# A change to a kernel

A Trainium2 kernel in raw Bass. Each change is traced through the code before it is run; then its result is given, and at the end why.

## The inputs

From the reference program:

~~~python
D_MODEL = 1024
BATCH = 1
SEQ = 256
DEPTH = 1
D_MIX = D_MODEL
D_CONV = D_MIX // 2
D_RET = D_MIX - D_CONV
N_RET_HEADS = 4
RET_HEAD_DIM = D_RET // N_RET_HEADS
CONV_WIDTH = 31
CHUNK = 128
D_FF = ((8 * D_MODEL // 3 + 255) // 256) * 256
D_PLE = 256
ROPE_BASE = 10000.0
EPS = 1e-6
D_IN = 2 * D_CONV + 4 * D_RET
DEPTH_2 = 2
GRID_W = 64
CTX_LEN = 256
N_MIXERS = 2
HEAD_DIM = 64
DA_HEADS = D_MODEL // (2 * HEAD_DIM)
NA_HEADS = D_MODEL // HEAD_DIM
NA_WIN_ROWS = 8
NA_WIN_COLS = 16
D_FF_2 = ((8 * D_MODEL + 3 * 256 - 1) // (3 * 256)) * 256
ROPE_THETA = 10000.0
Q_BLOCK = 128
_drawn_inputs = setup_inputs
def setup_inputs(seed=0):
    out = dict(first_inputs(seed))
    for name, value in second_inputs(seed + 1).items():
        if name != "x":
            out[name + "_2"] = value
    return out
def setup_inputs(seed=0):
    import zlib
    import numpy as np
    out = dict(_drawn_inputs(seed))
    spreads = {}
    factors = {'mix_pre_norm': 4.377,
     'conv_dw_b': 4.599,
     'conv_ln_w': 8.0,
     'conv_ln_b': 8.0,
     'mix_post_norm': 7.416,
     'ffn_pre_norm': 7.502,
     'ffn_post_norm': 8.0,
     'ple_post_norm': 8.0,
     'ada_b_2': 4.408,
     'norm_mix_2': 8.0,
     'norm_ffn_2': 5.067,
     'da_lambda_q1_2': 7.526,
     'da_lambda_k1_2': 8.0,
     'da_subln_2': 8.0,
     'na_rpb_2': 200.0,
     'norm_final_2': 23.274}
    for name, (base, spread) in spreads.items():
        noise = np.random.default_rng([zlib.crc32(name.encode()), seed]).standard_normal(out[name].shape)
        drawn = base * np.exp(spread * noise) if base else spread * noise
        out[name] = __import__('jax').numpy.asarray(drawn.astype(out[name].dtype))
    for name, factor in factors.items():
        out[name] = (out[name] * factor).astype(out[name].dtype)
    return out
~~~

## The kernel

This version passes the check below. Parts that the changes do not touch are left out, as marked.

~~~python
from contextlib import ExitStack
import numpy as np
import concourse.bass as bass
from concourse import mybir
F32 = mybir.dt.float32
F32R = mybir.dt.float32r
BF16 = mybir.dt.bfloat16
ALU = mybir.AluOpType
ACT = mybir.ActivationFunctionType
AX_X = mybir.AxisListType.X
P = 128
D = 1024
KT = D // P
SEQ = 256
NT = 2 * SEQ
# ... lines 16 to 18 left out
HALF = 4
UNIT = HALF * 256
SLOTS = 4
CONV_W = 31
CONV_T = 4
RET_H = 4
DA_H = 8
# ... lines 26 to 32 stand in the diff
    def __init__(self, name, step0, steps, pair0):
        self.name, self.step0, self.steps, self.pair0 = name, step0, steps, pair0
        self.per_pair = 3 if name.startswith("dn") else 1
        self.body = 1 if name == "pp" else 2 * self.per_pair
        self.iters = steps // self.body
        self.pairs = 4 if name == "pp" else steps // self.per_pair
def plan():
    out, step, pair = {}, 0, 0
    for name, steps in PHASES:
# ... lines 42 to 45 left out
PH, STEPS = plan()
UNITS = 2 * STEPS
XL_COUNT = {"m0": 6 * KT, "f0": 8 * KT, "m1": 10 * KT, "f1": 11 * KT}
SUMMED = {"post1": "out", "fpost1": "dn", "ple1": "pg", "f0": "wo0", "m1": "dn0", "f1": "wo1", "final": "dn1"}
NORMS = ["pre1", "post1", "fpre1", "fpost1", "ple1", "m0", "f0", "m1", "f1", "final"]
PCOLS = [("mix_pre", KT), ("mix_post", KT), ("ffn_pre", KT), ("ffn_post", KT), ("ple_post", KT), ("final", KT),
         ("n_mix", 2 * KT), ("n_ffn", 2 * KT), ("ada_b", 96), ("conv_w", CONV_T * CONV_W), ("conv_b", CONV_T),
         ("ln_w", CONV_T), ("ln_b", CONV_T), ("subln", 1), ("lam", 256)]
PAT = {}
_at = 0
for _n, _w in PCOLS:
    PAT[_n] = (_at, _w)
    _at += _w
# ... lines 59 to 76 stand in the diff
        def S(name):
            if name not in sems:
                sems[name] = ctx.enter_context(nc.semaphore(name))
            return sems[name]
        base = nc.sbuf_base
        base = (base + 31) // 32 * 32
# ... lines 83 to 94 left out
        class Region:
            def __init__(self, offset, size):
                self.o, self.end = offset, offset + size
            def take(self, name, shape, dt=F32):
                o = self.o
                self.o = (o + 4 * int(np.prod(shape[1:])) + 31) // 32 * 32
                assert self.o <= self.end, (name, self.o - self.end)
                return at(name, shape, o, dt)
        h = sb("h", [P, KT, NT])
        xs_at = cursor[0]
        xh = sb("xh", [P, KT, NT], F32R)
# ... lines 106 to 113 left out
        ones = sb("ones", [P, P])
# ... lines 115 to 117 left out
        lam4 = sb("lam4", [P, 8])
# ... lines 119 to 121 left out
        BIG = 4 * FT * NT * 2
        assert big_at + BIG <= base + arena_bytes, big_at + BIG - base - arena_bytes
        sq = at("sq", [P, KT, NT], xs_at)
        fh = {SEQ: at("fh1", [P, FT, SEQ], big_at, F32R), NT: at("fh2", [P, FT, NT], big_at, F32R)}
        fl = {SEQ: at("fl1", [P, FT, SEQ], big_at + 4 * FT * SEQ, F32R),
              NT: at("fl2", [P, FT, NT], big_at + 4 * FT * NT, F32R)}
# ... lines 128 to 134 stand in the diff
        sw = r.take("sw", [P, 8, SEQ])
        st = r.take("st", [P, RET_H, 384])
        on = r.take("on", [P, 2, RET_H, P])
        dt_ = r.take("dt_", [P, RET_H, 384])
        rcs = r.take("rcs", [P, 2, SEQ])
        ssq = r.take("ssq", [P, 8])
# ... lines 141 to 144 left out
        mix = at("mix", [P, KT, SEQ], y_at)
# ... lines 146 to 174 left out
        ps = ctx.enter_context(nc.psum_tensor("ps", [P, 8, 512], F32))
        def par_ap(name, a=0, n=None):
            o, w = PAT[name]
            n = w - a if n is None else n
            return prm[:, o + a:o + a + n]
# ... lines 180 to 184 left out
        bank_free = S("bank_free")
        def par_ap(name, a=0, n=None):
            o, w = PAT[name]
            n = w - a if n is None else n
            return prm[:, o + a:o + a + n]
        def run(eng, ph, body, peel=0):
            if ph.iters - peel > 1:
                with eng.Fori(0, ph.iters - peel) as i:
                    body(i)
            elif ph.iters - peel == 1:
                body(0)
            for i in range(ph.iters - peel, ph.iters):
                body(i)
        def pair_done(eng, ph, i, pair):
            eng.wait_ge(units_done, i * (2 * ph.body) + (2 * ph.step0 + 2 * ph.per_pair * (pair + 1) + SLOTS))
        def steps(eng, iters, per, depth, step):
# ... lines 201 to 214 left out
        def settled(eng):
            eng.wait_ge(S("x_in"), 16)
        class Link:
# ... lines 218 to 223 left out
            def steps(self, iters, per, depth, links, step):
# ... lines 225 to 232 left out
                        self.n, self.off = self.n0 + links * (iters - 1), 0
                steps(self.eng, iters, per, depth, counted)
        block = ctx.enter_context(nc.Block())
        @block.sync
        def _(sp):
            def load(u_, slot):
# ... lines 239 to 245 stand in the diff
                sp.dma_start(ada[:, s % slots, :], wada[i * n + (a0 + s), :, :]).then_inc(ada_landed[s % slots], 16)
# ... lines 247 to 260 stand in the diff
            sp.dma_start(dt_[:], tab_ret[:, 0:RET_H * 384].rearrange("p (a b) -> p a b", a=RET_H))\
# ... lines 262 to 269 stand in the diff
                stream(2 * PH[name].step0, at_, name)
            stream(at_, UNITS)
            sp.wait_ge(S("final_ready"), KT)
            sp.dma_start(out, y[:, :, 0:SEQ]).then_inc(S("stored"), 16)
            sp.wait_ge(S("stored"), 16)
        @block.gpsimd
        def _(pool):
            def low(u_, slot):
                pool.wait_ge(hi_ready, u_ + 1)
                nc.gpsimd.tensor_tensor(wl[:, slot, :, :], raw[:, slot, :, :], wh[:, slot, :, :].bitcast(F32),
                                        ALU.subtract).then_inc(lo_ready, 1)
            pool.sem_inc(lo_ready, SLOTS)
            nc.gpsimd.memset(eps[:], EPS).then_inc(S("consts"), 1)
            nc.gpsimd.memset(ones[:], 1.0).then_inc(S("consts"), 1)
            def lows(u0, u1):
                with pool.Fori(0, (u1 - u0) // SLOTS) as i:
                    for s in range(SLOTS):
                        low(i * SLOTS + (u0 + s), (u0 + s) % SLOTS)
# ... lines 288 to 294 stand in the diff
            with pool.Fori(0, DA_H // 2) as i:
                for hh in range(2):
                    pool.wait_ge(S("s_ready"), i * 6 + (3 * hh + 3))
                    hd = bass.ds(i * 2 + hh, 1)
                    nc.gpsimd.tensor_tensor(rtmp[:, hh, :, :], sww[:, :, hd, :].rearrange("p m a b -> p m (a b)"),
                                            rope[:, 1:2, :].to_broadcast([P, 2, SEQ]), ALU.mult)
                    nc.gpsimd.tensor_tensor(qkr[:, hh, :, 0:SEQ], qk[:, :, hd, 0:SEQ].rearrange("p m a b -> p m (a b)"),
                                            rope[:, 0:1, :].to_broadcast([P, 2, SEQ]), ALU.mult).then_inc(S("rope_mul"), 1)
# ... lines 303 to 307 left out
            pool.wait_ge(bank_free, PH["wo1"].pair0 + 2)
# ... lines 309 to 316 left out
        def _(act):
            def high(u_, n, slot):
                act.wait_ge(landed[slot], n * 16)
                act.wait_ge(units_done, u_ + 1)
                nc.scalar.activation(wh[:, slot, :, :], raw[:, slot, :, :], ACT.Copy).then_inc(hi_ready, 1)
            def high_step(ph, i, j):
                for half in range(2):
                    c = 2 * (ph.step0 + j + 1) + half
                    if isinstance(i, int) and c + 2 * ph.body * i >= UNITS:
                        return
                    high(i * (2 * ph.body) + c, i * (2 * ph.body // SLOTS) + (c // SLOTS + 1), c % SLOTS)
            def stream_only(ph, peel=0):
                def body(i):
                    for j in range(ph.body):
                        high_step(ph, i, j)
                run(act, ph, body, peel)
            def preload(func):
                nc.scalar.activation(idle[:], eps[:], func)
            def root(name, n):
                preload(ACT.Sqrt)
                act.wait_ge(S("sum_ready"), NORMS.index(name) + 1)
                nc.scalar.activation(rstd[:, 0:n], ps[:, 4, 0:n], ACT.Sqrt, scale=1.0 / D, bias=eps[:, 0:1])\
                    .then_inc(S("root_ready"), 1)
            def norm(name, src, n, h_count=None):
                for k in range(KT):
                    if h_count is not None:
                        act.wait_ge(S("h_ready"), h_count + k + 1)
                    nc.scalar.activation(sq[:, k, 0:n], src[:, k, 0:n], ACT.Square).then_inc(S("sq_ready"), 1)
                root(name, n)
            def split(sem, count0, src, n, scale=None):
                for k in range(KT):
                    act.wait_ge(S(sem), count0 + k + 1)
                    nc.scalar.activation(xh[:, k, 0:n], src[:, k, 0:n], ACT.Copy,
                                         scale=1.0 if scale is None else scale[:, k:k + 1]).then_inc(S("xh_ready"), 1)
            def split_shifted(count0, l, shift, n):
                for k in range(KT):
                    act.wait_ge(S("xr_ready"), count0 + k + 1)
                    for c in range(n // SEQ):
                        t = slice(c * SEQ, c * SEQ + SEQ)
# ... lines 356 to 395 stand in the diff
            split("xr_ready", KT, y, SEQ, par_ap("ffn_pre"))
            def gate_up(ph, n, f0):
                def body(i):
                    for j in range(2):
                        high_step(ph, i, j)
                        pair_done(act, ph, i, j)
                        act.wait_ge(S("f_lo"), i * 2 + (f0 + j + 1))
                        nc.scalar.activation(sil[:, j, 0:n], ps[:, 2 * j, 0:n], ACT.Silu).then_inc(S("silu_ready"), 1)
                        act.wait_ge(bank_free, i * 2 + (ph.pair0 + j + 3))
                        settled(act)
                        nc.scalar.activation(fh[n][:, i * 2 + j, :], ft[:, j, 0:n], ACT.Copy).then_inc(S("f_hi"), 1)
# ... lines 407 to 410 left out
            act.wait_ge(bank_free, PH["pp"].pair0 + 2)
# ... lines 412 to 414 left out
            nc.scalar.activation(pth[:], ptf[:], ACT.Copy).then_inc(S("p_hi"), 1)
            high_step(PH["pp"], 0, 0)
            split("h_ready", KT, h, SEQ)
            def gate_e(i):
                ph = PH["pg"]
                for j in range(2):
                    high_step(ph, i, j)
                    pair_done(act, ph, i, j)
                    act.wait_ge(bank_free, i * 2 + (ph.pair0 + j + 1))
                    nc.scalar.activation(sil[:, j, :].rearrange("p (a b) -> p a b", a=2),
                                         ps[:, 2 * j:2 * j + 2, 0:SEQ], ACT.Sigmoid).then_inc(S("sigm_ready"), 1)
            preload(ACT.Sigmoid)
            run(act, PH["pg"], gate_e)
            root("ple1", SEQ)
            act.wait_ge(S("h_ready"), 3 * KT)
# ... lines 430 to 435 stand in the diff
                split_shifted((2 + 2 * l) * KT, l, 0, NT)
                stream_only(PH[f"q{l}"])
                if l == 1:
                    act.wait_ge(S("xl_ready"), XL_COUNT["m1"])
                    act.dma_start(mask[:], tab_mask).then_inc(S("mask_in"), 16)
                    for t in range(2):
                        for rr in range(2):
                            row0 = 2 * t + rr
                            for kr in range(4):
                                src = bass.AP(rpb.tensor, (kr + 7 - row0) * 31 + 15 - 63, [[1, 64], [15 * 31, NA_H], [1, 64]])
# ... lines 446 to 448 left out
                if l == 0:
                    act.wait_ge(bank_free, PH["v0"].pair0 + 2)
                    for b in range(4):
                        src, dst = slice(32 * b, 32 * b + 32), slice(32 * (b ^ 1), 32 * (b ^ 1) + 32)
                        for m in range(2):
                            act.dma_start(sww[dst, m, :, :], qk[src, m, :, 0:SEQ]).then_inc(S("swap_in"), 16)
# ... lines 455 to 533 left out
        def _(pe):
# ... lines 535 to 544 left out
            def features(ph, n, a=xh, b=xl, ktiles=KT, fresh=None):
                def body(i):
                    for j in range(ph.body):
                        pair = j // ph.per_pair
                        if j % ph.per_pair == 0:
                            banks_ready(ph, i, pair)
                        for half in range(2):
                            slot = unit_ready(ph, i, j, half)
                            k0 = 2 * HALF * (j % ph.per_pair) + HALF * half
                            for o in range(2):
                                c = slice(o * P, o * P + P)
                                for kk in range(min(HALF, ktiles - k0)):
                                    k = k0 + kk
                                    if fresh and o == 0 and pair == 0:
                                        sem, n0, each = fresh
                                        pe.wait_ge(S(sem), n0 + each * (k + 1))
                                    mm = three(ps[:, 2 * pair + o, 0:n], wh[:, slot, kk, c], wl[:, slot, kk, c],
                                               a[:, k, 0:n], b[:, k, 0:n], k == 0, k == ktiles - 1)
                            mm.then_inc(units_done, 1)
                run(pe, ph, body)
            def tokens(ph, tiles):
                def body(i):
                    for j in range(2):
                        banks_ready(ph, i, j)
                        for half in range(2):
                            slot = unit_ready(ph, i, j, half)
                            for t in range(tiles):
                                o = ps[:, 2 * j + t // 2, (t % 2) * 256:(t % 2) * 256 + 256]
                                for kk in range(HALF):
# ... lines 574 to 578 left out
                                    mm = nc.tensor.matmul(o, xa, wl[:, slot, kk, :], start=False, stop=s1_,
# ... lines 580 to 582 left out
            def norm_sum(name, n):
# ... lines 584 to 586 left out
                if name in SUMMED:
                    pe.wait_ge(S("acc_ready"), 5 * list(SUMMED).index(name) + 5)
                    for k in range(2):
                        mm = nc.tensor.matmul(ps[:, 4, 0:n], ones[:], square_sums(name, n)[1][:, k, :], start=k == 0, stop=k == 1)
                else:
                    tiles = sum(KT for other in NORMS[:m] if other not in SUMMED)
                    for k in range(KT):
                        pe.wait_ge(S("sq_ready"), tiles + k + 1)
                        mm = nc.tensor.matmul(ps[:, 4, 0:n], ones[:], sq[:, k, 0:n], start=k == 0, stop=k == KT - 1)
                mm.then_inc(S("sum_ready"), 1)
            pe.sem_inc(units_done, SLOTS)
            for name, n in (("s_ready", 6), ("pt_psum", 2), ("pv_done", 2), ("ns_ready", 8),
                            ("npt_psum", 2), ("npv_done", 2)):
                pe.sem_inc(S(name), n)
# ... lines 601 to 618 stand in the diff
                nc.tensor.matmul(ps[:, 2, c], st[:, hd, 0:P], vb[:, 0, c], start=True, stop=True)
# ... lines 620 to 639 stand in the diff
            features(PH["gu"], SEQ, fresh=("xl_ready", 2 * KT, 1))
            features(PH["dn"], SEQ, fh[SEQ], fl[SEQ], FT, fresh=("f_lo", 2, 1))
            norm_sum("fpost1", SEQ)
            ph = PH["pp"]
            pe.wait_ge(S("p_lo"), 1)
            slots = [unit_ready(ph, 0, 0, half) for half in range(2)]
            flat = [(wh[:, s, :, :].rearrange("p a b -> p (a b)"), wl[:, s, :, :].rearrange("p a b -> p (a b)")) for s in slots]
            for pair in range(4):
                pe.wait_ge(bank_free, ph.pair0 + pair + 1)
                for o in range(2 * pair, 2 * pair + 2):
                    for k in range(2):
                        mm = three(ps[:, 2 * (pair % 2) + o % 2, 0:SEQ], flat[k][0][:, o * P:o * P + P],
                                   flat[k][1][:, o * P:o * P + P], pth[:, k, :], ptl[:, k, :], k == 0, k == 1)
                if pair < 3:
                    mm.then_inc(S("pp_ready"), 1)
            mm.then_inc(units_done, 2)
            features(PH["pg"], SEQ, fresh=("xl_ready", 3 * KT, 1))
            norm_sum("ple1", SEQ)
            for l in range(2):
# ... lines 659 to 664 left out
                if l == 0:
                    def scores(v, hh, k3, q):
                        pe.wait_ge(S("e_ready"), v * 4 + 4)
                        for m in range(2):
                            rows = slice(64 * m, 64 * m + 64)
                            if k3 < 2:
                                mm = nc.tensor.matmul(ps[:, 2 * q + m, :], qkr[rows, hh, 0, k3 * P:k3 * P + P],
                                                      qkr[rows, hh, 1, :], start=True, stop=True)
                            else:
                                for t in range(2):
                                    mm = nc.tensor.matmul(ps[:, 2 * q + m, t * 256:t * 256 + 256],
# ... lines 676 to 713 left out
                else:
# ... lines 715 to 720 left out
                    def nvalues(v, tile, hh, q):
                        pe.wait_ge(S("npt_ready"), v + 3)
                        pe.wait_ge(S("no_taken"), v + 1)
                        for c in range(4):
                            mm = nc.tensor.matmul(ps[:, 6 + q, 0:64], pt1[:, q, c, :],
# ... lines 726 to 742 left out
                    for t in range(2):
                        for b in range(2):
                            for hd in range(4):
                                c = (4 * b + hd) * P
                                mm = nc.tensor.transpose(ps[:, b + 2 * t, hd * P:hd * P + P], o1[:, t, c:c + P], ident[:])
                            mm.then_inc(S("no_t"), 1)
# ... lines 749 to 755 left out
        def _(dve):
            link = Link(dve, "dve_link")
# ... lines 758 to 760 left out
                dve.sem_inc(S(name), n)
            V.memset(up[:, :, 0:CONV_W - 1], 0.0)
            dve.wait_ge(S("prm_in"), 16)
            for m in range(2):
                V.tensor_tensor(y[:, m, 0:64], par_ap("lam", 128 * m, 64), par_ap("lam", 128 * m + 64, 64), ALU.mult)\
# ... lines 766 to 774 stand in the diff
                link(V.reciprocal(rstd[:, 0:n], rstd[:, 0:n]))
            def lagged(first, then, lag):
                for k in range(KT + lag):
                    if k < KT:
                        first(k)
                    if k >= lag:
                        then(k - lag)
            def scale_in(src, n, gain):
                def scaled(k):
                    V.tensor_tensor(y[:, k, 0:n], src[:, k, 0:n], rstd[:, 0:n], ALU.mult).then_inc(S("xr_ready"), 1)
                def low(k):
                    xh_count[0] += 1
                    dve.wait_ge(S("xh_ready"), xh_count[0])
                    V.scalar_tensor_tensor(xl[:, k, 0:n], y[:, k, 0:n], gain[:, k:k + 1], xh[:, k, 0:n].bitcast(F32),
                                           ALU.mult, ALU.subtract).then_inc(S("xl_ready"), 1)
                lagged(scaled, low, 2)
            def modulate(l, w, n):
                parts = [slice(c * SEQ, c * SEQ + SEQ) for c in range(n // SEQ)]
                def scaled(k):
# ... lines 794 to 796 left out
                    ins.then_inc(S("xr_ready"), 1)
                def low(k):
                    for c, t in enumerate(parts):
                        xh_count[0] += 1
                        dve.wait_ge(S("xh_ready"), xh_count[0])
                        V.scalar_tensor_tensor(xl[:, k, t], y[:, k, t], mod[:, l, 24 * w + k, c:c + 1],
                                               xh[:, k, t].bitcast(F32), ALU.add, ALU.subtract).then_inc(S("xl_ready"), 1)
                lagged(scaled, low, 2)
# ... lines 805 to 811 stand in the diff
                                i * (16 * 2 * per // slots) + 16 * (slot_tenants(ph.name, s % slots) + s // slots + 1))
                    for c in range(2):
                        dve.wait_ge(ada_used, i * (2 * per) + (a0 + s + ADA_SLOTS))
                        ins = V.scalar_tensor_tensor(unread[:, c, :], ada[:, s % slots, :], 1.0, csb[:, c, :],
                                                     ALU.mult, ALU.mult,
                                                     accum_out=mod[:, l, bass.ds(i * (2 * per) + (first + s), 1), c])
                    ins.then_inc(ada_used, 1)
            def modulation(l):
                dve.wait_ge(ada_used, (l + 1) * ADA_UNITS + ADA_SLOTS)
# ... lines 821 to 823 left out
                for w, name in enumerate(("n_mix", "n_ffn")):
                    V.scalar_tensor_tensor(gsc[:, l, w, :, :], mod[:, l, 8 + 24 * w:16 + 24 * w, :], 1.0,
                                           par_ap(name, l * KT, KT).unsqueeze(2).to_broadcast([P, KT, 2]),
                                           ALU.add, ALU.mult).then_inc(S("gsc_ready"), 1)
# ... lines 828 to 834 left out
            def add_normed(src, gain):
# ... lines 836 to 838 left out
                def add(k):
# ... lines 840 to 857 left out
            def take(ph, n, dst, falling=False, norm=None):
                def body(i):
                    for j in range(2):
                        condition(ph, i, j)
                        pair_done(dve, ph, i, j)
                        src, to = ps[:, 2 * j:2 * j + 2, 0:n], dst[:, bass.ds(i * 4 + 2 * j, 2), 0:n]
                        if falling:
                            src = src.rearrange("p a (r c) -> p a r c", c=64)[:, :, :, ::-1]
                            to = to.rearrange("p a (r c) -> p a r c", c=64)
                        V.tensor_scalar(to, src, 1.0, None, ALU.mult).then_inc(bank_free, 1)
                        add_squares(norm, n, ph, i, j, to)
                clear_sums(norm, n)
                run(dve, ph, body)
            def take_tokens(ph, tiles, dst):
                def body(i):
                    for j in range(2):
                        condition(ph, i, j)
                        pair_done(dve, ph, i, j)
                        V.tensor_scalar(dst[:, :, bass.ds(i * 512 + 256 * j, 256)],
                                        ps[:, 2 * j:2 * j + tiles // 2, :].rearrange("p a (b c) -> p (a b) c", b=2),
                                        1.0, None, ALU.mult).then_inc(bank_free, 1)
                run(dve, ph, body)
            def take_gated(ph, n, l, w, norm):
                def body(i):
                    for j in range(2):
# ... lines 883 to 890 left out
                        ins.then_inc(bank_free, 1)
# ... lines 892 to 894 left out
            def gate_up(ph, n, f0):
                def body(i):
                    for j in range(2):
                        condition(ph, i, j)
                        dve.wait_ge(S("f_lo"), i * 2 + (f0 + j + 1))
                        dve.wait_ge(S("silu_ready"), i * 2 + (f0 + j + 1))
                        V.tensor_tensor(ft[:, j, 0:n], sil[:, j, 0:n], ps[:, 2 * j + 1, 0:n], ALU.mult).then_inc(bank_free, 1)
                        dve.wait_ge(S("f_hi"), i * 2 + (f0 + j + 1))
                        f1 = bass.ds(i * 2 + j, 1)
                        V.tensor_tensor(fl[n][:, f1, :].rearrange("p a b -> p (a b)"), ft[:, j, 0:n],
# ... lines 905 to 932 stand in the diff
            cw0 = PAT["conv_w"][0]
            with dve.Fori(1, CONV_W) as i:
                for c in range(CONV_T):
                    dve.wait_ge(S("conv_tap"), i * CONV_T + (c - CONV_T + 1))
# ... lines 937 to 955 stand in the diff
            add_normed(y, par_ap("mix_post"))
            recip("fpre1", SEQ)
            scale_in(h, SEQ, par_ap("ffn_pre"))
            gate_up(PH["gu"], SEQ, 0)
            take(PH["dn"], SEQ, y, norm="fpost1")
# ... lines 961 to 963 left out
            V.tensor_tensor(ptl[:], ptf[:], pth[:].bitcast(F32), ALU.subtract).then_inc(S("p_lo"), 1)
            low_of(h, SEQ)
            ph = PH["pp"]
            for pair in range(4):
                if pair < 3:
                    dve.wait_ge(S("pp_ready"), pair + 1)
                else:
                    dve.wait_ge(units_done, 2 * ph.step0 + 2 + SLOTS)
                b = 2 * (pair % 2)
                V.tensor_copy(ppo[:, 2 * pair:2 * pair + 2, :], ps[:, b:b + 2, 0:SEQ]).then_inc(bank_free, 1)
# ... lines 974 to 979 stand in the diff
                    add_squares("ple1", SEQ, ph, i, j, pp2)
            clear_sums("ple1", SEQ)
            run(dve, PH["pg"], gated_e)
            recip("ple1", SEQ)
            add_normed(ppo, par_ap("ple_post"))
            for l in range(2):
# ... lines 986 to 989 left out
                if l == 0:
# ... lines 991 to 993 left out
                    dve.wait_ge(bank_free, PH["wo0"].pair0 + 2)
                    def maxima(v, q, k3, r6):
                        dve.wait_ge(S("s_ready"), v + 7)
                        src = ps[:, 2 * q:2 * q + 2, :]
# ... lines 998 to 1006 left out
                    def combine(v, q, k3, r6):
                        dve.wait_ge(S("e_ready"), v * 4 + 12)
                        tiles = 1 if k3 < 2 else 2
# ... lines 1010 to 1104 left out
def shape_tables():
# ... lines 1106 to 1110 left out
    for hd in range(RET_H):
# ... lines 1112 to 1122 left out
    half = np.concatenate([ar, ac, ar, ac])
# ... lines 1124 to 1132 left out
def axial_order():
    one = np.concatenate([np.arange(0, 16), np.arange(32, 48), np.arange(16, 32), np.arange(48, 64)])
    return (np.arange(0, D, 64)[:, None] + one[None, :]).ravel()
def kernel(**inputs):
    import concourse.bacc as _bacc
    from concourse.bass_utils import run_bass_kernel_spmd as _run
# ... lines 1139 to 1145 stand in the diff
    for l in range(2):
        qkv = g["da_wqkv_2" if l == 0 else "na_wqkv_2"][0]
        q, k, v = qkv[:, :D], qkv[:, D:2 * D], qkv[:, 2 * D:]
        if l == 0:
            q, k = q[:, axial_order()], k[:, axial_order()]
        parts += [tiles_of(q), tiles_of(k), tiles_of(v), tiles_of(g["da_wo_2" if l == 0 else "na_wo_2"][0])]
        gu = g["ffn_w_gate_up_2"][l]
# ... lines 1153 to 1168 left out
    xin = feature_tiles(np.concatenate([g["x"][0], g["ctx_2"][0]], axis=0))
# ... lines 1170 to 1181 left out
~~~

## The check

Each version is built for the chip and then run in the instruction-level simulator with its race detector on. The run must end, and the outputs must be finite and agree with the reference within bounds. A version can fail by a data race, a semaphore race, a deadlock, NaN or inf, wrong values, a read of memory that it has not written, or a refusal by the build. The simulator fills memory that was never written with NaN and refuses most reads of bytes that still belong to an earlier tile.

## Change 1, to the kernel above

~~~diff
--- before.py
+++ after.py
@@ -26,7 +26,7 @@
 NA_H = 16
 LAM_INIT = 0.2
 NEG = -1.0e37
-PHASES = [("in_f", 10), ("in_v", 2), ("out", 4), ("gu", 22), ("dn", 12), ("pp", 1), ("pg", 4)]
+PHASES = [("in_u", 4), ("in_f", 6), ("in_v", 2), ("out", 4), ("gu", 22), ("dn", 12), ("pp", 1), ("pg", 4)]
 for _l in range(2):
     PHASES += [(f"q{_l}", 4), (f"k{_l}", 4), (f"v{_l}", 4), (f"wo{_l}", 4), (f"gu{_l}", 22), (f"dn{_l}", 12)]
 class Phase:
@@ -59,18 +59,18 @@
 NPAR = _at
 ADA_UNITS = 6 * D // P
 ADA_SLOTS = 4
-ADA_WOVEN = {}
-_at = 0
-for _n, _per, _slots in (("in_f", 1, 2), ("gu", 1, 2), ("dn", 4, 4), ("q0", 4, 4), ("k0", 4, 4), ("v0", 4, 4)):
-    ADA_WOVEN[_n] = (_per, _slots, _at)
+ADA_WOVEN = {"in_u": (1, 2, 0, 2)}
+_at = 2
+for _n, _per, _slots in (("out", 2, 4), ("gu", 1, 2), ("dn", 4, 4), ("pg", 2, 4), ("q0", 4, 4), ("k0", 3, 3), ("v0", 3, 3)):
+    ADA_WOVEN[_n] = (_per, _slots, _at, _per * PH[_n].pairs)
     _at += _per * PH[_n].pairs
-assert _at == 2 * ADA_UNITS and ADA_WOVEN["q0"][2] == ADA_UNITS
+assert _at == 2 * ADA_UNITS and ADA_WOVEN["pg"][2] == ADA_UNITS
 def slot_tenants(name, s):
     n = 0
-    for other, (per, slots, _) in ADA_WOVEN.items():
+    for other, (_, slots, _, units) in ADA_WOVEN.items():
         if other == name:
             return n
-        n += per * PH[other].pairs // slots if s < slots else 0
+        n += units // slots if s < slots else 0
 def build(nc, wall, wada, cond, xin, pin, par, tab, tab_ret, tab_rope, tab_mask, rpb, out):
     with ExitStack() as ctx:
         sems = {}
@@ -128,7 +128,7 @@
         sil = at("sil", [P, 2, NT], y_at)
         ft = at("ft", [P, 2, NT], y_at + 8 * NT)
         r = Region(big_at, BIG)
-        u = r.take("u", [P, 20, SEQ])
+        u = r.take("u", [P, 16, SEQ])
         vb = r.take("vb", [P, 2, 512])
         up = r.take("up", [P, CONV_T, CONV_W - 1 + SEQ])
         cy = r.take("cy", [P, CONV_T, SEQ])
@@ -239,7 +239,7 @@
                 sp.wait_ge(lo_ready, u_ + 1)
                 sp.dma_start(raw[:, slot, :, :], wall[u_, :, :, :]).then_inc(landed[slot], 16)
             def load_ada(name, i, s):
-                per, slots, a0 = ADA_WOVEN[name]
+                per, slots, a0, _ = ADA_WOVEN[name]
                 n = 2 * per
                 sp.wait_ge(ada_used, a0 + ADA_SLOTS)
                 sp.wait_ge(ada_used, i * n + (a0 + s + 1 + ADA_SLOTS - slots))
@@ -247,14 +247,17 @@
             def stream(u0, u1, name=None):
                 n = SLOTS if name is None else 4 * PH[name].per_pair
                 a = 0 if name is None else 2 * ADA_WOVEN[name][0]
-                with sp.Fori(0, (u1 - u0) // n) as i:
-                    for s in range(n):
-                        load(i * n + (u0 + s), (u0 + s) % SLOTS)
-                        for s_ in range(s * a // n, (s + 1) * a // n):
-                            load_ada(name, i, s_)
+                if u1 - u0 >= n:
+                    with sp.Fori(0, (u1 - u0) // n) as i:
+                        for s in range(n):
+                            load(i * n + (u0 + s), (u0 + s) % SLOTS)
+                            for s_ in range(s * a // n, (s + 1) * a // n):
+                                load_ada(name, i, s_)
                 for u_ in range(u0 + (u1 - u0) // n * n, u1):
                     load(u_, u_ % SLOTS)
-            sp.dma_start(h[:], xin).then_inc(S("x_in"), 16)
+            sp.dma_start(h[:, :, 0:SEQ], xin[:, :, 0:SEQ]).then_inc(S("x_in"), 16)
+            for s in range(2):
+                load(s, s)
             sp.dma_start(prm[:], par).then_inc(S("prm_in"), 16)
             sp.dma_start(csb[:], bass.AP(cond.tensor, 0, [[0, P], [D, 2], [1, D]])).then_inc(S("cond_in"), 16)
             sp.dma_start(ident[:], tab).then_inc(S("tab_in"), 16)
@@ -262,8 +265,13 @@
                 .then_inc(S("ret_in"), 16)
             sp.dma_start(rcs[:], tab_ret[:, RET_H * 384:].rearrange("p (a b) -> p a b", a=2))\
                 .then_inc(S("ret_in"), 16)
-            at_ = 0
-            for name in ADA_WOVEN:
+            for u_ in range(2, 2 * PH["in_u"].steps):
+                load(u_, u_ % SLOTS)
+                if u_ in (3, 4):
+                    load_ada("in_u", 0, u_ - 3)
+            sp.dma_start(h[:, :, SEQ:NT], xin[:, :, SEQ:NT]).then_inc(S("ctx_in"), 16)
+            at_ = 2 * PH["in_u"].steps
+            for name in list(ADA_WOVEN)[1:]:
                 if at_ < 2 * PH[name].step0:
                     stream(at_, 2 * PH[name].step0)
                 at_ = 2 * (PH[name].step0 + PH[name].steps)
@@ -288,7 +296,19 @@
                 for u_ in range(u0 + (u1 - u0) // SLOTS * SLOTS, u1):
                     low(u_, u_ % SLOTS)
             ends = [2 * PH[f"wo{l}"].step0 + 2 for l in range(2)]
-            lows(0, ends[0])
+            first = 2 * PH["out"].step0 + 2
+            lows(0, first)
+            pool.wait_ge(S("ret_swap"), 32)
+            pool.wait_ge(S("ret_in"), 32)
+            for part in range(2):
+                tiles = slice(4 * part, 4 * part + 4)
+                at_u = slice(4 + 4 * part, 8 + 4 * part)
+                nc.gpsimd.tensor_tensor(sw[:, tiles, :], sw[:, tiles, :], rcs[:, 1:2, :].to_broadcast([P, 4, SEQ]), ALU.mult)
+                nc.gpsimd.tensor_tensor(u[:, at_u, :], u[:, at_u, :], rcs[:, 0:1, :].to_broadcast([P, 4, SEQ]), ALU.mult)\
+                    .then_inc(S("ret_mul"), 1)
+                pool.wait_ge(S("ret_mul"), part + 1)
+                nc.gpsimd.tensor_tensor(u[:, at_u, :], u[:, at_u, :], sw[:, tiles, :], ALU.add).then_inc(S("ret_roped"), 1)
+            lows(first, ends[0])
             pool.wait_ge(S("rope_in"), 16)
             pool.wait_ge(S("swap_in"), 8 * 16)
             pool.wait_ge(bank_free, PH["wo0"].pair0 + 2)
@@ -356,40 +376,65 @@
                         nc.scalar.activation(xh[:, k, t], y[:, k, t], ACT.Identity,
                                              bias=mod[:, l, 8 * shift + k, c:c + 1]).then_inc(S("xh_ready"), 1)
             act.sem_inc(S("ne_ready"), 2)
+            act.wait_ge(S("x_in"), 16)
+            for k in range(KT):
+                nc.scalar.activation(sq[:, k, 0:SEQ], h[:, k, 0:SEQ], ACT.Square).then_inc(S("sq_ready"), 1)
+            for u_ in range(2):
+                high(u_, 1, u_)
+            act.wait_ge(S("consts"), 2)
+            root("pre1", SEQ)
+            split("xr_ready", 0, y, SEQ, par_ap("mix_pre"))
             act.wait_ge(S("cond_in"), 16)
             nc.scalar.activation(csb[:], csb[:], ACT.Silu).then_inc(S("cond_ready"), 1)
-            for u_ in range(2):
-                high(u_, 1, u_)
             act.wait_ge(S("lam_dot"), 1)
             nc.scalar.activation(lam4[:, 2:4], lam4[:, 0:2], ACT.Exp).then_inc(S("lam_exp"), 1)
-            act.wait_ge(S("x_in"), 16)
-            act.wait_ge(S("consts"), 2)
-            norm("pre1", h, SEQ)
-            split("xr_ready", 0, y, SEQ, par_ap("mix_pre"))
-            stream_only(PH["in_f"])
-            act.wait_ge(bank_free, PH["in_v"].pair0 + 2)
-            for half in range(2):
-                a, b = slice(64 * half, 64 * half + 64), slice(64 - 64 * half, 128 - 64 * half)
-                act.dma_start(sw[a, :, :], u[b, 8:16, :]).then_inc(S("ret_swap"), 16)
-            stream_only(PH["in_v"])
-            nc.scalar.activation(u[:, 4:8, :], u[:, 4:8, :], ACT.Sigmoid).then_inc(S("sig_ready"), 1)
-            nc.scalar.activation(u[:, 16:20, :], u[:, 16:20, :], ACT.Silu).then_inc(S("gate_ready"), 1)
+            def take(ph, i, j, dst, src, func):
+                pair_done(act, ph, i, j)
+                act.wait_ge(bank_free, i * 2 + (ph.pair0 + j + 2))
+                settled(act)
+                nc.scalar.activation(dst, src, func).then_inc(bank_free, 1)
+            preload(ACT.Sigmoid)
+            for j in range(2):
+                high_step(PH["in_u"], 0, j)
+                take(PH["in_u"], 0, j, u[:, 2 * j:2 * j + 2, :], ps[:, 2 * j:2 * j + 2, 0:SEQ], ACT.Sigmoid)
+            for j in range(2):
+                high_step(PH["in_u"], 1, j)
+            def take_qkg(i):
+                gate = isinstance(i, int)
+                if gate:
+                    act.wait_ge(bank_free, PH["in_f"].pair0 + 4 + 2)
+                    for half in range(2):
+                        a, b = slice(64 * half, 64 * half + 64), slice(64 - 64 * half, 128 - 64 * half)
+                        act.dma_start(sw[a, :, :], u[b, 4:12, :]).then_inc(S("ret_swap"), 16)
+                for j in range(2):
+                    high_step(PH["in_f"], i, j)
+                    take(PH["in_f"], i, j, u[:, bass.ds(i * 4 + (2 * j + 4), 2), :], ps[:, 2 * j:2 * j + 2, 0:SEQ],
+                         ACT.Silu if gate else ACT.Copy)
+            run(act, PH["in_f"], take_qkg, peel=1)
+            for j in range(2):
+                high_step(PH["in_v"], 0, j)
+                take(PH["in_v"], 0, j, vb[:, :, 256 * j:256 * j + 256],
+                     ps[:, 2 * j:2 * j + 1, :].rearrange("p a (b c) -> p (a b) c", b=2), ACT.Copy)
+            act.wait_ge(S("dev_ready"), 1)
+            nc.scalar.activation(sq[:, 0:4, 0:SEQ], cy[:], ACT.Square).then_inc(S("dev_sq"), 1)
             act.wait_ge(S("ret_o"), 1)
             nc.scalar.activation(on[:], ps[:, 2:4, :].rearrange("p a (b c) -> p a b c", b=RET_H), ACT.Square)\
                 .then_inc(S("ret_sq"), 1)
             act.wait_ge(S("ret_ssq"), 1)
             nc.scalar.activation(ssq[:], ssq[:], ACT.Sqrt, scale=1.0 / P, bias=eps[:, 0:1]).then_inc(S("ret_root"), 1)
-            act.wait_ge(S("dev_ready"), 1)
-            nc.scalar.activation(sq[:, 0:4, 0:SEQ], cy[:], ACT.Square).then_inc(S("dev_sq"), 1)
             act.wait_ge(S("ln_sum"), 2)
             nc.scalar.activation(rstd[:, 0:SEQ], ps[:, 5, 0:SEQ], ACT.Sqrt, scale=1.0 / 512, bias=eps[:, 0:1])\
                 .then_inc(S("ln_root"), 1)
+            preload(ACT.Silu)
             act.wait_ge(S("ln_scaled"), 1)
             for c in range(CONV_T):
                 nc.scalar.activation(mix[:, c, :], cy[:, c, :], ACT.Silu, scale=par_ap("ln_w", c, 1),
                                      bias=par_ap("ln_b", c, 1)).then_inc(S("mix_conv"), 1)
-            act.wait_ge(S("mix_conv"), CONV_T)
-            split("mix_ret", 0, mix, SEQ)
+                act.wait_ge(S("mix_conv"), c + 1)
+                nc.scalar.activation(xh[:, c, 0:SEQ], mix[:, c, :], ACT.Copy).then_inc(S("xh_ready"), 1)
+            act.wait_ge(S("mix_ret"), 1)
+            for c in range(CONV_T, KT):
+                nc.scalar.activation(xh[:, c, 0:SEQ], mix[:, c, :], ACT.Copy).then_inc(S("xh_ready"), 1)
             stream_only(PH["out"])
             root("post1", SEQ)
             norm("fpre1", h, SEQ, 0)
@@ -430,6 +475,7 @@
             act.dma_start(rope[:], tab_rope).then_inc(S("rope_in"), 16)
             for l in range(2):
                 if l == 0:
+                    act.wait_ge(S("ctx_in"), 16)
                     norm("m0", h, NT)
                 else:
                     root("m1", NT)
@@ -601,18 +647,23 @@
             pe.wait_ge(S("consts"), 2)
             pe.wait_ge(S("tab_in"), 16)
             norm_sum("pre1", SEQ)
-            features(PH["in_f"], SEQ, fresh=("xl_ready", 0, 1))
+            features(PH["in_u"], SEQ, fresh=("xl_ready", 0, 1))
+            features(PH["in_f"], SEQ)
             tokens(PH["in_v"], 2)
-            pe.wait_ge(S("ret_roped"), 1)
+            pe.wait_ge(S("ret_roped"), 2)
             pe.wait_ge(bank_free, PH["out"].pair0 + 2)
             for hd in range(RET_H):
                 b = hd % 2
                 if hd >= 2:
                     pe.wait_ge(S("ret_s"), hd - 1)
-                q_, k_ = u[:, 8 + hd, :], u[:, 12 + hd, :]
+                q_, k_ = u[:, 4 + hd, :], u[:, 8 + hd, :]
                 nc.tensor.matmul(ps[:, b, 0:256], k_[:, 0:P], q_, start=True, stop=True)
                 nc.tensor.matmul(ps[:, b, 256:384], k_[:, P:256], q_[:, P:256], start=True, stop=True)\
                     .then_inc(S("ret_sc"), 1)
+            pe.wait_ge(S("conv_tap"), CONV_T * CONV_W)
+            for c in range(CONV_T):
+                mm = nc.tensor.matmul(ps[:, 4, 0:SEQ], ones[:], cy[:, c, :], start=c == 0, stop=c == CONV_T - 1)
+            mm.then_inc(S("ln_sum"), 1)
             for hd in range(RET_H):
                 pe.wait_ge(S("ret_s"), hd + 1)
                 c = slice(hd * P, hd * P + P)
@@ -620,20 +671,16 @@
                 nc.tensor.matmul(ps[:, 3, c], st[:, hd, P:256], vb[:, 0, c], start=True, stop=False)
                 mm = nc.tensor.matmul(ps[:, 3, c], st[:, hd, 256:384], vb[:, 1, c], start=False, stop=True)
             mm.then_inc(S("ret_o"), 1)
+            pe.wait_ge(S("dev_sq"), 1)
+            for c in range(CONV_T):
+                mm = nc.tensor.matmul(ps[:, 5, 0:SEQ], ones[:], sq[:, c, 0:SEQ], start=c == 0, stop=c == CONV_T - 1)
+            mm.then_inc(S("ln_sum"), 1)
             pe.wait_ge(S("ret_on"), 1)
             for hd in range(RET_H):
                 for t in range(2):
                     mm = nc.tensor.transpose(ps[:, hd // 2, (hd % 2) * 256 + t * P:(hd % 2) * 256 + t * P + P],
                                              on[:, t, hd, :], ident[:])
             mm.then_inc(S("ret_t"), 1)
-            pe.wait_ge(S("conv_tap"), CONV_T * CONV_W)
-            for c in range(CONV_T):
-                mm = nc.tensor.matmul(ps[:, 4, 0:SEQ], ones[:], cy[:, c, :], start=c == 0, stop=c == CONV_T - 1)
-            mm.then_inc(S("ln_sum"), 1)
-            pe.wait_ge(S("dev_sq"), 1)
-            for c in range(CONV_T):
-                mm = nc.tensor.matmul(ps[:, 5, 0:SEQ], ones[:], sq[:, c, 0:SEQ], start=c == 0, stop=c == CONV_T - 1)
-            mm.then_inc(S("ln_sum"), 1)
             features(PH["out"], SEQ, fresh=("xl_ready", KT, 1))
             norm_sum("post1", SEQ)
             norm_sum("fpre1", SEQ)
@@ -766,9 +813,6 @@
                     .then_inc(S("lam_mul"), 1)
             dve.wait_ge(S("lam_mul"), 2)
             V.tensor_reduce(lam4[:, 0:2], y[:, 0:2, 0:64], AX_X, ALU.add).then_inc(S("lam_dot"), 1)
-            dve.wait_ge(S("lam_exp"), 1)
-            link(V.tensor_tensor(lam4[:, 4:5], lam4[:, 3:4], lam4[:, 2:3], ALU.subtract))
-            link(V.tensor_scalar(lam4[:, 5:6], lam4[:, 4:5], -LAM_INIT, None, ALU.add))
             xl_count, xh_count, xr_count = [0], [0], [0]
             def recip(name, n):
                 dve.wait_ge(S("root_ready"), NORMS.index(name) + 1)
@@ -805,7 +849,7 @@
             def condition(ph, i, j):
                 if ph.name not in ADA_WOVEN:
                     return
-                per, slots, a0 = ADA_WOVEN[ph.name]
+                per, slots, a0, _ = ADA_WOVEN[ph.name]
                 for s in range(per * j, per * j + per):
                     l, first = a0 // ADA_UNITS, a0 % ADA_UNITS
                     dve.wait_ge(ada_landed[s % slots],
@@ -905,28 +949,21 @@
                                         fh[n][:, f1, :].rearrange("p a b -> p (a b)").bitcast(F32),
                                         ALU.subtract).then_inc(S("f_lo"), 1)
                 run(dve, ph, body)
-            dve.wait_ge(S("cond_ready"), 1)
             recip("pre1", SEQ)
             scale_in(h, SEQ, par_ap("mix_pre"))
-            take(PH["in_f"], SEQ, u)
-            take_tokens(PH["in_v"], 2, vb)
-            dve.wait_ge(S("ret_swap"), 32)
-            dve.wait_ge(S("ret_in"), 32)
-            V.tensor_tensor(u[:, 8:16, :], u[:, 8:16, :], rcs[:, 0:1, :].to_broadcast([P, 8, SEQ]), ALU.mult)
-            link(V.tensor_tensor(sw[:], sw[:], rcs[:, 1:2, :].to_broadcast([P, 8, SEQ]), ALU.mult))
-            V.tensor_tensor(u[:, 8:16, :], u[:, 8:16, :], sw[:], ALU.add).then_inc(S("ret_roped"), 1)
-            for hd in range(RET_H):
-                dve.wait_ge(S("ret_sc"), hd + 1)
-                V.tensor_tensor(st[:, hd, :], ps[:, hd % 2, 0:384], dt_[:, hd, :], ALU.mult).then_inc(S("ret_s"), 1)
-            dve.wait_ge(S("ret_sq"), 1)
-            V.tensor_reduce(ssq[:], on[:].rearrange("p a b c -> p (a b) c"), AX_X, ALU.add).then_inc(S("ret_ssq"), 1)
-            dve.wait_ge(S("ret_root"), 1)
-            link(V.reciprocal(ssq[:], ssq[:]))
-            V.tensor_tensor(on[:].rearrange("p a b c -> p (a b) c"),
-                            ps[:, 2:4, :].rearrange("p a (b c) -> p (a b) c", c=P),
-                            ssq[:].unsqueeze(2).to_broadcast([P, 8, P]), ALU.mult).then_inc(S("ret_on"), 1)
-            dve.wait_ge(S("sig_ready"), 1)
-            link(V.tensor_tensor(up[:, :, CONV_W - 1:], u[:, 0:4, :], u[:, 4:8, :], ALU.mult))
+            dve.wait_ge(S("cond_ready"), 1)
+            dve.wait_ge(S("lam_exp"), 1)
+            link(V.tensor_tensor(lam4[:, 4:5], lam4[:, 3:4], lam4[:, 2:3], ALU.subtract))
+            link(V.tensor_scalar(lam4[:, 5:6], lam4[:, 4:5], -LAM_INIT, None, ALU.add))
+            ph = PH["in_u"]
+            for j in range(2):
+                condition(ph, 0, j)
+            for j in range(2):
+                pair_done(dve, ph, 1, j)
+                dve.wait_ge(bank_free, ph.pair0 + 4 + j)
+                V.tensor_tensor(up[:, 2 * j:2 * j + 2, CONV_W - 1:], ps[:, 2 * j:2 * j + 2, 0:SEQ], u[:, 2 * j:2 * j + 2, :],
+                                ALU.mult).then_inc(bank_free, 1)
+            dve.wait_ge(bank_free, ph.pair0 + 4 + 2)
             for c in range(CONV_T):
                 V.tensor_scalar(cy[:, c, :], up[:, c, 0:SEQ], par_ap("conv_w", c * CONV_W, 1), par_ap("conv_b", c, 1),
                                 ALU.mult, ALU.add).then_inc(S("conv_tap"), 1)
@@ -937,19 +974,29 @@
                     V.scalar_tensor_tensor(cy[:, c, :], up[:, c, bass.ds(i, SEQ)], prm[:, bass.ds(i + (cw0 + c * CONV_W), 1)],
                                            cy[:, c, :], ALU.mult, ALU.add).then_inc(S("conv_tap"), 1)
             dve.wait_ge(S("conv_tap"), CONV_T * CONV_W)
-            dve.wait_ge(S("ret_t"), 1)
-            dve.wait_ge(S("gate_ready"), 1)
-            V.tensor_tensor(mix[:, 4:8, :], ps[:, 0:2, :].rearrange("p a (b c) -> p (a b) c", b=2), u[:, 16:20, :], ALU.mult)\
-                .then_inc(S("mix_ret"), KT)
+            dve.wait_ge(S("ret_in"), 32)
+            for hd in range(RET_H):
+                dve.wait_ge(S("ret_sc"), hd + 1)
+                V.tensor_tensor(st[:, hd, :], ps[:, hd % 2, 0:384], dt_[:, hd, :], ALU.mult).then_inc(S("ret_s"), 1)
             dve.wait_ge(S("ln_sum"), 1)
             for c in range(CONV_T):
                 ins = V.scalar_tensor_tensor(cy[:, c, :], ps[:, 4, 0:SEQ], -1.0 / 512, cy[:, c, :], ALU.mult, ALU.add)
             ins.then_inc(S("dev_ready"), 1)
+            dve.wait_ge(S("ret_sq"), 1)
+            V.tensor_reduce(ssq[:], on[:].rearrange("p a b c -> p (a b) c"), AX_X, ALU.add).then_inc(S("ret_ssq"), 1)
+            dve.wait_ge(S("ret_root"), 1)
+            link(V.reciprocal(ssq[:], ssq[:]))
+            V.tensor_tensor(on[:].rearrange("p a b c -> p (a b) c"),
+                            ps[:, 2:4, :].rearrange("p a (b c) -> p (a b) c", c=P),
+                            ssq[:].unsqueeze(2).to_broadcast([P, 8, P]), ALU.mult).then_inc(S("ret_on"), 1)
             dve.wait_ge(S("dev_ready"), 1)
             dve.wait_ge(S("ln_root"), 1)
             link(V.reciprocal(rstd[:, 0:SEQ], rstd[:, 0:SEQ]))
             V.tensor_tensor(cy[:], cy[:], rstd[:, 0:SEQ].unsqueeze(1).to_broadcast([P, CONV_T, SEQ]), ALU.mult)\
                 .then_inc(S("ln_scaled"), 1)
+            dve.wait_ge(S("ret_t"), 1)
+            V.tensor_tensor(mix[:, 4:8, :], ps[:, 0:2, :].rearrange("p a (b c) -> p (a b) c", b=2), u[:, 12:16, :], ALU.mult)\
+                .then_inc(S("mix_ret"), 1)
             low_of(mix, SEQ)
             take(PH["out"], SEQ, y, norm="post1")
             recip("post1", SEQ)
@@ -974,6 +1021,7 @@
             def gated_e(i):
                 ph = PH["pg"]
                 for j in range(2):
+                    condition(ph, i, j)
                     dve.wait_ge(S("sigm_ready"), i * 2 + (j + 1))
                     pp2 = ppo[:, bass.ds(i * 4 + 2 * j, 2), :]
                     V.tensor_tensor(pp2, pp2, sil[:, j, :].rearrange("p (a b) -> p a b", a=2), ALU.mult).then_inc(bank_free, 1)
@@ -1139,7 +1187,7 @@
     g = {k: np.asarray(v) for k, v in inputs.items()}
     w_in = g["w_in"][0]
     c = [w_in[:, 512 * k:512 * k + 512] for k in range(6)]
-    w_in = np.concatenate([c[0], c[1], c[2], c[3], c[5], c[4]], axis=1)
+    w_in = np.concatenate([c[1], c[0], c[2], c[3], c[5], c[4]], axis=1)
     parts = [tiles_of(w_in), tiles_of(g["w_out"][0]),
              gate_up_tiles(g["w_ffn_gate"][0], g["w_ffn_up"][0]), down_tiles(g["w_ffn_down"][0]),
              g["w_ple_proj"][0].reshape(2, P, HALF, 256), tiles_of(g["w_ple_gate"][0])]
~~~

### Trace

1. The hunks in order.
- PHASES: `in_f` 10 becomes `in_u` 4 + `in_f` 6.
- ADA_WOVEN gains a unit count and new phases; `slot_tenants` follows it.
- `u` shrinks from 20 to 16 tiles.
- SP: `load_ada` unpacking, guarded `stream`, split load of `h` (`x_in`, `ctx_in`), hand-unrolled in_u loads.
- Pool: rotary work on `u`, `sw` (`ret_mul`, `ret_roped`).
- ACT: early squares, `take`/`take_qkg`/in_v evacuation to `u` and `vb` with `bank_free` increments, reordered norm work, `mix` split by hand, `ctx_in` wait.
- PE: in_u/in_f features, `ret_roped` 2, new u indices, LN sums moved.
- DVE: lam4 tail moved, in_u product, conv earlier, reordered tail, `condition` in pg.
- Host: columns c[1], c[0] swapped.

2. ADA counts. Pairs are in_u 4, out 4, gu 22, dn 12/3 = 4, pg 4, q0/k0/v0 4. Units are 2 + 8 + 22 + 16 = 48 = ADA_UNITS, so pg starts at 48. Then 8 + 16 + 12 + 12 = 48, total 96. The assertion `ADA_WOVEN["pg"][2] == ADA_UNITS` holds.

3. ADA slots. Does each wait match its landing? For k0 a body has 6 units in 3 slots, and the step is 16*6//3 = 32, two landings per slot. For out it is 16*4//4 = 16, one landing. Tenants before pg: slot 0 has 1 + 2 + 11 + 4 = 18, slot 2 has 0 + 2 + 0 + 4 = 6. These equal the loads issued. Reuse waits on `i * n + (a0 + s + 1 + ADA_SLOTS - slots)`, the previous tenant consumed. The definition of `unread` is left out; it stays a DVE-only scratch in the printed lines.

4. SP stream. in_u issues units 0, 1, then 2, 3, ada 0, 4, ada 1, 5, 6, 7. Unit 4 needs `lo_ready` 5, i.e. low(0), which needs ACT's high(0), issued right after the squares. Then `stream(8, 24)` is 4 trips, and out covers 24 to 31. gu begins at 32, dn at 76, ending at 100. pp gives `stream(100, 102)`; 2 < 4 skips the Fori and the tail loads both. pg starts at 102, q0 at 110. No unit is skipped or repeated.

5. Does SP block the out phase? ada 0 of out waits `ada_used` 6, met by DVE's two in_u conditions. Body 0 loads 24–27 and ada 0–3 before it needs any consumption in out; load(27) needs low(23), an in_v unit. In body 1, ada 4 waits 7, met by DVE's first out condition. No cycle.

6. bank_free begins two above the pairs taken, as the waits show. in_u trip 0: ACT waits 2 and makes 3, waits 3 and makes 4. Trip 1: DVE waits `ph.pair0 + 4 + j` = 4, makes 5, then waits 5 and makes 6. in_f: ACT waits 6 first. Its peeled last trip i=2 waits `PH["in_f"].pair0 + 4 + 2` = 10, four in_f pairs taken. in_v ends at 14 = `PH["out"].pair0 + 2`. Two engines increment, yet each increment follows the previous one, so no value can be met two ways.

7. in_u data. c[1] fills pairs 0 and 1, with the sigmoid into u 0:4; c[0] in pairs 2 and 3 is multiplied from PSUM. `pair_done(dve, ph, 1, 0)` is 4 + 2 + 4 = 10, units 0–5 done. u is written before 4 is reached. DVE has one PSUM input, which the Trainium skill's PSUM page permits. Shapes are [P,2,256] on all three. Conv waits 6, so `up` is complete.

8. ACT highs. Start 0, 1; in_u issues 2,3 / 4,5 / 6,7 / 8,9; in_f j=0 gives 10,11; in_v's j=1 gives 24,25. Units 8,9 need units 4,5 done, which need banks that ACT already released. in_f writes u tiles 4 + 4i + 2j: 4–7 q, 8–11 k, and 12–15 gate with Silu at i=2. That fits 16 tiles.

9. Pool lows(0, 26): six trips plus units 24, 25, whose highs do not depend on rotary. Pool then waits `ret_swap` 32, two DMAs of 16 each, so both have landed. The DMAs were issued after u 4:12 was written, and their reads of u are over before Pool rewrites it. The third instruction reads sw and u after `ret_mul`. Does that cover the first multiply, which has no increment? Each Q7 core takes its instructions in FIFO order (the Trainium skill's tensor engine page), and the second's completion needs every core, so the first is finished too. Partitions also coincide.

10. PE waits `ret_roped` 2, so q and k are both rotated; indices 4+hd and 8+hd match. vb was written by ACT before bank_free reached 14. in_v uses banks 0 and 2, and ACT reads `2*j:2*j+1`, each as two 256-column tiles.

11. Cycle check of the tail. DVE finishes the conv, then serves ret_sc 1–4. PE issues all scores, then ln_sum 1 into bank 4, values into 2 and 3, then waits dev_sq. DVE makes dev_ready from ln_sum 1. ACT squares cy, waits ret_o, makes ret_sq, waits ret_ssq, makes ret_root, then waits ln_sum 2. DVE makes ret_on before waiting ln_root. PE makes ln_sum 2 before waiting ret_on. Every wait points to an earlier item on its producer.

12. PSUM and aliases. Bank 4 is read by DVE while PE writes 2 or 3, which are other banks. ACT reads 2:4 before DVE does (ret_root). Transposes into 0, 1 follow ret_on, after all ret_s reads. sq shares xh's address: ACT squares cy only after in_v's `pair_done`, and rewrites xh only after ln_sum 2.

13. mix. ACT splits tiles 0–3 after own `mix_conv` waits, so xh_ready may be satisfied before DVE's `mix_ret` instruction. May PE then write bank 0 while DVE still reads banks 0:2? PE waits xl_ready KT+1. That increment belongs to a DVE instruction queued behind mix_ret, and VectorE is strict FIFO, so the PSUM read is over. Tiles 4–7 go through mix_ret 1 to ACT, then xh_ready to low_of, whose body is left out; its count remains eight.

14. Removed waits. The lam4 tail now follows scale_in. The reduce still reads y before scale_in overwrites it, on the same FIFO engine with a linked reciprocal between. ACT does Exp after split, and DVE waits lam_exp afterwards, so no cycle. sig_ready and gate_ready are gone: u 12:16 is finished before bank_free 14, hence before ret_t. cond_ready still precedes the first condition.

15. h columns SEQ:NT land under ctx_in. In the printed lines the first reader is norm m0, behind `act.wait_ge(S("ctx_in"), 16)`; DVE reads h later through root_ready. Earlier norms, splits and scales cover only SEQ. prm reaches ACT through xr_ready, after DVE's prm_in.

16. Weighing: no fault was found. The riskiest new access is the two-engine evacuation with shared bank_free; ACT's wait `i * 2 + (ph.pair0 + j + 2)` and DVE's `ph.pair0 + 4 + j` close it. Residual doubt lies in left-out lines such as the place of `unread`, `banks_ready` and `low_of`. The forecast is that it should pass.

Verdict before the run: it passes the check (chance of passing: 80 in 100).

### Result

The version passed the check.

## Why change 1 passed

A near version deadlocked:

~~~text
DeadlockException: Deadlock detected!
simulate(): machine quiescent with 55 timeline(s) still parked — deadlock:
  core 0 I-1242: parked on SemWait { wait: SyncWait { sync_type: semaphore, id: 136, ant_name: Some("xr_ready"), wait_mode: sem_ge_imm, wait_value: Some(1), wait_reg: None }, receive_overhead_ns: 8 }
  core 0 I-140: parked on SemWait { wait: SyncWait { sync_type: semaphore, id: 105, ant_name: Some("lo_ready"), wait_mode: sem_ge_imm, wait_value: Some(7), wait_reg: None }, receive_overhead_ns: 0 }
[cut]
~~~

From that version to this one:

~~~diff
--- before.py
+++ after.py
@@ -814,7 +814,4 @@
             dve.wait_ge(S("lam_mul"), 2)
             V.tensor_reduce(lam4[:, 0:2], y[:, 0:2, 0:64], AX_X, ALU.add).then_inc(S("lam_dot"), 1)
-            dve.wait_ge(S("lam_exp"), 1)
-            link(V.tensor_tensor(lam4[:, 4:5], lam4[:, 3:4], lam4[:, 2:3], ALU.subtract))
-            link(V.tensor_scalar(lam4[:, 5:6], lam4[:, 4:5], -LAM_INIT, None, ALU.add))
             xl_count, xh_count, xr_count = [0], [0], [0]
             def recip(name, n):
@@ -956,4 +953,7 @@
             scale_in(h, SEQ, par_ap("mix_pre"))
             dve.wait_ge(S("cond_ready"), 1)
+            dve.wait_ge(S("lam_exp"), 1)
+            link(V.tensor_tensor(lam4[:, 4:5], lam4[:, 3:4], lam4[:, 2:3], ALU.subtract))
+            link(V.tensor_scalar(lam4[:, 5:6], lam4[:, 4:5], -LAM_INIT, None, ALU.add))
             ph = PH["in_u"]
             for j in range(2):
~~~

The risk was in the reordered start. ACT now runs `root("pre1", SEQ)` and `split("xr_ready", 0, y, SEQ, par_ap("mix_pre"))` before the `ACT.Exp` that increments `lam_exp`. That split waits for `xr_ready`, whose first increments come from DVE's `scale_in`. DVE must therefore reach `scale_in` without waiting for `lam_exp`. This version does so: `dve.wait_ge(S("lam_exp"), 1)` stands after `scale_in(h, SEQ, par_ap("mix_pre"))`.

The near version kept that wait directly after the `lam_dot` reduce. DVE stopped there, and ACT stopped at its first split tile. The message prints this second half: a wait on `xr_ready` for 1. DVE's own line is not printed; that it was parked on `lam_exp` follows from the code and the diff, whose only moved lines are that wait and the two instructions behind it. The other printed wait, `lo_ready` for 7, fits SP's `load(6, ...)`. It needs low(2), hence high(2), which ACT issues only in `high_step(PH["in_u"], 0, 0)`, behind the same split.

The kernel before the change had the early DVE wait too. There ACT ran the Exp ahead of `norm("pre1", h, SEQ)` and the split, so no cycle formed.

The deciding rule comes from the code: each engine's stream stops at an unmet wait, so one stream must not hold a first increment behind a wait for a second while the other stream holds that second increment behind a wait for the first. The simulator pass settles nothing about the chip.

The trace in hindsight. Step 14 decided it: "ACT does Exp after split, and DVE waits lam_exp afterwards, so no cycle", the order that the near version broke. It gave that one sentence and ranked the shared `bank_free` evacuation as riskier; recounted, that chain holds: in_u takes it from 2 to 6, the peeled gate trip waits 10, and out starts at 14. Steps 3, 13 and 16 touch left-out lines: `unread`, `low_of`, `banks_ready`. The result settles these doubts for the simulated run only. The order in step 13 between the `mix_ret` read and PE's write to bank 0 rests on VectorE's FIFO queue; the chip was not run.

To carry over. When one engine's start is reordered so that an increment moves behind a wait on a second engine, check that the second engine's wait for that increment also moved behind the work that the first one now needs.
